# A change to a kernel

A Trainium2 kernel in raw Bass. Each change is traced through the code before it is run; then its result is given, and at the end why.

## The inputs

From the reference program:

~~~python
D_MODEL = 1024
BATCH = 1
SEQ = 256
DEPTH = 2
CHUNK = 64
Q_BLOCK = 128
HEAD_DIM = 64
A_HEADS = 4
B_HEADS = 8
C_HEADS = 8
IDX_HEADS = 4
IDX_DIM = 64
TOPK_MAX = 256
N_BRANCHES = 3
D_FF = 4 * D_MODEL
PLE_DIM = 256
ROPE_THETA = 10000.0
EPS = 1e-6
A_QK = A_HEADS * 2 * HEAD_DIM
A_V = A_HEADS * 2 * HEAD_DIM
A_WIDTH = A_V
B_WIDTH = B_HEADS * HEAD_DIM
C_WIDTH = C_HEADS * HEAD_DIM
IN_SPLITS = (A_QK, A_QK, A_V, B_WIDTH, B_WIDTH, B_WIDTH, C_WIDTH, C_WIDTH, C_WIDTH,
             IDX_HEADS * IDX_DIM, IDX_DIM, IDX_HEADS, N_BRANCHES * D_MODEL)
W_IN_COLS = (2 * A_QK + A_V + 3 * B_WIDTH + 3 * C_WIDTH + IDX_HEADS * IDX_DIM + IDX_DIM
             + IDX_HEADS + N_BRANCHES * D_MODEL)
RET_HEADS = 4
RET_DK = 128
RET_DV = 256
RET_QK = RET_HEADS * RET_DK
RET_V = RET_HEADS * RET_DV
ROPE_BASE = 10000.0
HG_HEADS = 8
HG_DK = 128
HG_DV = 128
HG_K = HG_HEADS * HG_DK
HG_V = HG_HEADS * HG_DV
HG_BLOCK = 16
SWA_HQ = 16
SWA_HKV = 4
SWA_HD = 64
SWA_WINDOW = 128
def setup_inputs(seed=0):
    out = dict(first_inputs(seed))
    for name, value in second_inputs(seed + 1).items():
        if name != "x":
            out[name + "_2"] = value
    return out
def setup_inputs(seed=0):
    import zlib
    import numpy as np
    out = dict(_drawn_inputs(seed))
    spreads = {}
    factors = {'c_q_norm': 4.73,
     'c_k_norm': 4.968,
     'ple_norm': 4.416,
     'hgrn_norm_g_2': 24.697,
     'swa_sinks_2': 31.155}
    for name, (base, spread) in spreads.items():
        noise = np.random.default_rng([zlib.crc32(name.encode()), seed]).standard_normal(out[name].shape)
        drawn = base * np.exp(spread * noise) if base else spread * noise
        out[name] = __import__('jax').numpy.asarray(drawn.astype(out[name].dtype))
    for name, factor in factors.items():
        out[name] = (out[name] * factor).astype(out[name].dtype)
    return out
~~~

## The kernel

This version passes the check below. Parts that the changes do not touch are left out, as marked.

~~~python
import math
from contextlib import ExitStack
import numpy as np
import concourse.bass as bass
from concourse import mybir
F32 = mybir.dt.float32
F32R = mybir.dt.float32r
I32 = mybir.dt.int32
ALU = mybir.AluOpType
ACT = mybir.ActivationFunctionType
AX = mybir.AxisListType.X
P = 128
S = 256
T = S // P
D = 1024
KD = D // P
HD = 64
CH = 64
NB = 512
RAW = 4
SPLIT = 3
KT = 4
TILE = KT * NB
DEPTH = 2
# ... lines 25 to 27 left out
HG_PAIR = 2 * HG_BLOCK
# ... lines 29 to 31 left out
N_EXPERTS = 8
# ... lines 33 to 59 left out
    same = (r[:, None] // HG_PAIR) == (r[None, :] // HG_PAIR)
# ... lines 61 to 76 left out
    at, n = {}, 0
    for name, a in parts.items():
        at[name] = (n, a.shape[1])
# ... lines 80 to 87 left out
def column_tiles(name, layer, rows, c0, n, role="block", block=None):
# ... lines 89 to 103 left out
            new = list(column_tiles(up, layer, KD, c, w, "up", j))
        last = late_up and j == len(blocks) - 1
# ... lines 106 to 112 left out
def block_to_turn(tiles, n):
    if n + 1 < len(tiles) and tiles[n + 1].get("before_down") and tiles[n + 1]["k"] == 0:
        return next(tile for tile in tiles if tile.get("behind_up"))
    if n + 1 < len(tiles) and tiles[n + 1].get("behind_up"):
        return None
    late = n >= 1 and tiles[n - 1]["block"] == tiles[n]["block"]
    if tiles[n]["role"] == "down" and tiles[n]["first"] and late:
        return tiles[n]
    if n + 1 < len(tiles) and tiles[n + 1]["role"] == "down" and tiles[n + 1]["first"]:
        if tiles[n + 1]["block"] != tiles[n]["block"]:
            return tiles[n + 1]
    return None
def in_two_rows(part):
    rows = [(0, 1), (1, 1), (2, 2), (4, 2), (6, 2)]
    part["tiles"][0:2] = [dict(part["tiles"][0], row=k * P, rows=r, k=k, last=k + r == KD) for k, r in rows]
    part["beside"] = {n + len(rows) - 2 if n > 1 else n: step for n, step in part["beside"].items()}
    return part
def product(use, name, of_layer, c0, n, rows=KD, **kw):
    return dict(use=use, tiles=list(column_tiles(name, of_layer, rows, c0, n)), **kw)
# ... lines 132 to 134 left out
def by_tokens(banks=None):
# ... lines 136 to 141 left out
    def add(kind, **kw):
        out.append(dict(kind=kind, **kw))
# ... lines 144 to 235 left out
def build(nc, a, out, const_at):
    stages = schedule()
    with ExitStack() as ctx:
        def sb(name, shape, dt=F32):
            return ctx.enter_context(nc.sbuf_tensor(name, [P] + shape, dt))
        def sem(name):
            return ctx.enter_context(nc.semaphore(name))
# ... lines 243 to 246 left out
        X = sb("x_residual", [T, D])
        HT = [sb(f"h_transposed_{part}", [KD, S], F32R) for part in ("high", "low")]
        YT = [sb(f"y_transposed_{part}", [KD, S], F32R) for part in ("high", "low")]
        RTR = sb("router_high_low", [KD, 2 * N_EXPERTS], F32R)
        at_projected = nc.sbuf_base
        PR = sb("projected", [T, 4992])
# ... lines 253 to 259 left out
        PT = sb("weights_transposed", [2, 384])
# ... lines 261 to 265 left out
        RSTD = sb("rsqrt", [32])
# ... lines 267 to 270 left out
        at = [0, 6 * KD, 6 * KD + DEPTH * 5 * HD, 6 * KD + DEPTH * (5 * HD + P), 6 * KD + DEPTH * (5 * HD + P + 16)]
# ... lines 272 to 293 left out
        PS = ctx.enter_context(nc.psum_tensor("banks", [P, 8, NB], F32))
# ... lines 295 to 306 left out
        LOGF = [y.rearrange("p k s -> p (k s)").rearrange("p (t d) -> p t d", t=T) for y in YT]
        operand = dict(HT=[x.rearrange("p k (t c) -> p k t c", t=T) for x in HT],
                       YT=[x.rearrange("p k (t c) -> p k t c", t=T) for x in YT],
# ... lines 310 to 315 left out
        SM = S2f[:, 0:768].rearrange("p (h k) -> p h k", h=2)
# ... lines 317 to 319 left out
        IS, ISW, EQ, GT, EQT = (S2f[:, i * 384:(i + 1) * 384] for i in range(5))
        by_tile = lambda x: (x[:, 0:P], x[:, P:3 * P])
        SQ = sb("square_sums", [T])
        ROWSUM = sb("row_sums", [T, 2])
        NEGMEAN = sb("minus_row_mean", [T])
        RX = sb("token_scale", [T])
        RXH = sb("half_token_scale", [T])
        RXQ = sb("query_token_scale", [T])
        ROUTE = PRf[:, 6464:6592].rearrange("p (t i e) -> p t i e", t=T, i=4)
        ROUTER = PRf[:, 6400:6464].rearrange("p (k e) -> p k e", k=KD)
        RT = PRf[:, 6144:6400].rearrange("p (i t e) -> p i t e", i=2, t=T)
        STATE = S1f[:, 0:1024].rearrange("p (s v) -> p s v", s=8)
        HA = S1f[:, 1024:1536].rearrange("p (b t q) -> p b t q", b=2, t=T)
        QS = S1f[:, 1536:2048].rearrange("p (b q) -> p b q", b=2)
        LAMB = PR[:, 0, 1536:1536 + DEPTH * 4 * HD].rearrange("p (l i d) -> p l i d", l=DEPTH, i=4)
        HID = PRf[:, 0:2048].rearrange("p (b t c) -> p b t c", b=2, t=T)
        SG = PRf[:, 2048:4096].rearrange("p (b t c) -> p b t c", b=2, t=T)
        HIDT = [y.rearrange("p (b k) s -> p b k s", b=2) for y in YT]
# ... lines 338 to 343 left out
        XG = [[by_feature(h.rearrange("p k s -> p (k s)")[:, 0:1024]) for h in HT],
              [by_feature(QKT_R.rearrange("p a c -> p (a c)")), by_feature(YT[1].rearrange("p k s -> p (k s)")[:, 1024:2048])]]
        XROWS = [[PR_R[:, 0, 1024:2048], PR_R[:, 1, 3648:4672]], [X_R[:, t] for t in range(T)]]
        YE = [h.rearrange("p k s -> p (k s)")[:, 1024:2048].rearrange("p (b c) -> p b c", b=2) for h in HT]
# ... lines 348 to 355 left out
        low_ready = sem("weights_low_ready")
        tile_used = sem("tile_used")
        x_high = sem("transposed_high_ready")
# ... lines 359 to 409 left out
        silu_ready = sem("silu_ready")
        xsilu_ready = sem("expert_silu_ready")
        hid_high = sem("hidden_high_ready")
        hid_low = sem("hidden_low_ready")
        xh_high = sem("expert_hidden_high_ready")
        hidden_ready = sem("hidden_ready")
        hid_turned = sem("hidden_turned")
# ... lines 417 to 449 left out
            def of(self, name):
                return self.n.get(name, 0)
            def add(self, name, k=1):
                self.n[name] = self.n.get(name, 0) + k
                return self.n[name]
        for n, st in enumerate(stages):
# ... lines 456 to 463 left out
        N_PAIRS = dict(A=4, C=4, W=8)
# ... lines 465 to 479 left out
            return next((n for n, tile in enumerate(p["tiles"]) if tile["last"] and "parts" not in p), 1)
        def second_block(p):
            return [tile for tile in p["tiles"] if tile["block"] == 1 and tile["last"]][0]
        def beside_of(p, n):
            return p.get("beside", {}).get(n, "").split(" + ") if n in p.get("beside", {}) else []
        J = D_EXP // NB
# ... lines 486 to 500 left out
        for st in stages:
# ... lines 502 to 507 left out
                for t, _, _ in turns_of(st, len(st["tiles"]) - 1):
# ... lines 509 to 517 left out
                    h += len(part["tiles"])
                for n, tile in enumerate(part["tiles"]):
# ... lines 520 to 526 left out
                    if tile["last"]:
# ... lines 528 to 546 left out
        def split_view(low, h, tile):
            if h < STATIC:
                return tile_view((WH, WL)[low], h % SPLIT, tile)
            buffer = (ring_high, ring_low)[low][(h - STATIC) % RING_SPLIT]
            return buffer[:, 0:tile["rows"] * tile["width"]].rearrange("p (k c) -> p k c", k=tile["rows"])
        def tile_view(buffer, slot, tile):
            return buffer[:, slot, 0:tile["rows"] * tile["width"]].rearrange("p (k c) -> p k c", k=tile["rows"])
        def raw_view(h, tile):
            buffer = raw[:, h % RAW] if h < STATIC else ring[(h - STATIC) % RING]
            return buffer[:, 0:tile["rows"] * tile["width"]].rearrange("p (k c) -> p k c", k=tile["rows"])
        def mlp_bank(st, tile):
            if st["use"] == "swiglu":
                return 2 * st["q"] if tile["role"] == "gate" else 2 * (1 - st["q"])
            return 2 * ((tile["block"] + st["q"]) % 2)
        def silus_before(stage):
            return sum(st["tiles"][-1]["block"] + 1 for st in stages if st["kind"] == "mlp" and st["h0"] < stage["h0"])
        static_tiles = [tile for st in stages if st["kind"] != "experts" for part in parts_of(st) for tile in part["tiles"]]
        seen = 0
        for st in stages:
# ... lines 566 to 568 left out
        block = ctx.enter_context(nc.Block())
        @block.sync
        def _(sp):
# ... lines 572 to 587 left out
            for st in stages:
                if st["kind"] == "experts":
                    def load(h, expert, done=0, first=False):
                        tile = st["tiles"][h % EXPERT]
                        src = a[tile["name"]][tile["layer"], bass.ds(expert, 1), tile["row"]:tile["row"] + tile["rows"] * P,
                                              tile["col"]:tile["col"] + tile["width"]].rearrange("e (k p) c -> p (e k) c", p=P)
                        sp.wait_ge(low_ready, STATIC + h - (RAW if first else RING) + 1 + done)
# ... lines 595 to 602 left out
            for t in range(T):
                for half in range(2):
                    cols = slice(half * NB, (half + 1) * NB)
                    sp.wait_ge(out_ready, 2 * t + half + 1)
                    sp.dma_start(out[0, t * P:(t + 1) * P, cols], X[:, t, cols]).then_inc(out_sem, 16)
            sp.wait_ge(out_sem, 16 * 2 * T)
        @block.tensor
        def _(pe):
            c = Count()
            ident = C("ident")
            def tile_products(h, tile, out_of, lhs, first, last, done=0, part=0, parts=1, tokens=None, signal=False):
                if part == 0:
                    pe.wait_ge(low_ready, h + 1 + done)
# ... lines 616 to 625 stand in the diff
                    mm.then_inc(tile_used, 1)
            entered = [0]
            def enter(n):
# ... lines 629 to 645 left out
            def turn_banks(t, banks):
                if t["source"] == "x":
                    pe.wait_ge(ident_in, 16)
                    pe.wait_ge(x_in if banks[0] < 2 else x_rest, 16)
                if t["source"] == "ple":
                    pe.wait_ge(ple_in, c.add("ple", 16))
                for b in banks:
# ... lines 653 to 658 left out
                            tr = nc.tensor.transpose(PS[:, t["banks"][b], k * P:(k + 1) * P], X[:, b // 2, col:col + P], ident)
                    for k in (2 * b, 2 * b + 1) if "tokens" not in t else ():
                        for i in range(T):
                            at = (k % 2) * S + i * P
                            tr = nc.tensor.transpose(PS[:, t["banks"][b], at:at + P],
                                                     buf[t["src"]][:, i, t["cols"][k]:t["cols"][k] + P], ident)
                    tr.then_inc(turned, 1)
                    turned_in[t["banks"][b]] = t["low"][b]
            def turn_in(st, t, banks):
                if st["kind"] == "index":
                    pe.wait_ge(qk_copied, c.of("qk"))
                elif t["source"] != "x":
                    enter(st["n"])
                turn_banks(t, banks)
# ... lines 673 to 680 left out
                tile, x = p["tiles"][n], operand[p["lhs"]]
# ... lines 682 to 689 left out
                tile_products(p["h0"] + n, tile, [PS[:, 2 * tile["pair"] + t, 0:tile["width"]] for t in range(T)],
                              lambda half, k, t: x[half][:, p.get("chunk", 0) + tile["k"] + k, t],
                              tile["k"] == 0, tile["last"], part=part, parts=parts, tokens=tokens, signal=signal)
# ... lines 693 to 705 left out
                parts = p["tiles"][n]["rows"] if at else 1
# ... lines 707 to 775 left out
            def pairs(st):
                use = st["use"]
                N = N_PAIRS[use]
# ... lines 779 to 962 left out
            def hgrn_heads(st):
# ... lines 964 to 983 left out
                def output_own(n):
# ... lines 985 to 988 left out
                    for t in range(T):
                        nc.tensor.matmul(PS[:, 6, t * P:(t + 1) * P], HA[:, n % 2, t, :],
                                         PR[:, t, 1024 + n * P:1024 + (n + 1) * P], start=t == 0, stop=True,
                                         skip_group_check=True)
                def output_earlier(n):
                    bank = 6
                    for g in range(1, blocks):
# ... lines 996 to 998 left out
                        mm = nc.tensor.matmul(PS[HG_PAIR * r:HG_PAIR * (r + 1), bank, t * P:(t + 1) * P],
                                              QS[:, n % 2, g * HG_PAIR:(g + 1) * HG_PAIR], STATE[:, (k - 1) % 8],
                                              start=False, stop=True, tile_position=(0, HG_PAIR * r),
                                              skip_group_check=True)
# ... lines 1003 to 1024 left out
            def mlp(st):
                two = st["use"] == "swiglu"
                tiles = st["tiles"]
                n_blocks = tiles[-1]["block"] + 1
                def gate_by_token(n, tokens):
                    if n == 0 and tokens == [0]:
                        by_act, by_dve = st["free"][0]
                        pe.wait_ge(act_evac, by_act)
                        pe.wait_ge(dve_evac, by_dve)
                    bank, w = mlp_bank(st, tiles[n]), tiles[n]["width"]
                    tile_products(st["h0"] + n, tiles[n], [PS[:, bank + t, 0:w] for t in range(T)],
                                  lambda part, k, t: HT[part][:, tiles[n]["k"] + k, t * P:(t + 1) * P],
                                  tiles[n]["k"] == 0, tiles[n]["last"], tokens=tokens)
                if "token_begin" in st:
                    begin_by_tokens(st["token_begin"], tiles[0:2], gate_by_token)
                for n, tile in enumerate(tiles):
                    if "token_begin" in st and n < 2:
                        continue
                    j, w = tile["block"], tile["width"]
                    bank = mlp_bank(st, tile)
                    inner = turns_of(st, n)
                    for t, banks, part in inner:
                        if part == 0:
                            turn_in(st, t, banks)
                    wait_operand(st, tile)
                    turned_block = block_to_turn(tiles, n)
                    if turned_block:
                        tb = turned_block["block"]
                        pe.wait_ge(hidden_ready, c.add("hidden"))
                        for i in range(turned_block["rows"]):
                            for t in range(T):
                                at = (i % 2) * S + t * P
                                tr = nc.tensor.transpose(PS[:, mlp_bank(st, dict(role="up", block=tb)) + i // 2, at:at + P],
                                                         HID[:, tb % 2, t, i * P:(i + 1) * P], ident)
                        tr.then_inc(hid_turned, 1)
                    if tile["role"] != "down":
                        if tile["k"] == 0:
                            if tile["role"] == "gate":
                                if j >= 1:
                                    pe.wait_ge(silu_ready, silus_before(st) + j)
                            elif j >= (1 if two else 2):
                                pe.wait_ge(hid_low, c.of("hid") + tile.get("before_down", False))
                            if j == 0 or (j == 1 and not two):
                                by_act, by_dve = st["free"][j if not two else tile["role"] == "up"]
                                pe.wait_ge(act_evac, by_act)
                                pe.wait_ge(dve_evac, by_dve)
                        out_of = [PS[:, bank + t, 0:w] for t in range(T)]
                        lhs = lambda part, k, t: HT[part][:, tile["k"] + k, t * P:(t + 1) * P]
                        first, last = tile["k"] == 0, tile["last"]
                    else:
                        if tile["first"]:
                            pe.wait_ge(hid_low, c.add("hid"))
                        out_of = [PS[:, 4 + 2 * t + tile["half"], :] for t in range(T)]
                        lhs = lambda part, k, t: HIDT[part][:, j % 2, k, t * P:(t + 1) * P]
                        first, last = j == 0, j == n_blocks - 1
                    if "token_end" in st and n >= len(tiles) - 2:
                        ends = ends + [(st["h0"] + n, tile, out_of, lhs, first, last)] if n == len(tiles) - 1 else [(st["h0"] + n, tile, out_of, lhs, first, last)]
                        if n == len(tiles) - 1:
                            for t in range(T):
                                for end in ends:
                                    tile_products(*end, tokens=[t], signal=t == 0)
                        continue
                    parts = tile["rows"] if any(part for _, _, part in inner) else 1
                    for part in range(parts):
                        for t, banks, at in inner:
                            if at == part and at:
                                turn_in(st, t, banks)
                        tile_products(st["h0"] + n, tile, out_of, lhs, first, last, part=part, parts=parts)
            def route(st):
                for t in range(T):
# ... lines 1095 to 1099 left out
                    for k in range(KD):
                        wait_low(st["turned"]["low"][2 * t + k // 4])
                        for xp in range(2):
                            mm = nc.tensor.matmul(PS[:, t, 0:16], HT[xp][:, k, t * P:(t + 1) * P], RTR[:, k, :],
                                                  start=k == 0 and xp == 0, stop=k == KD - 1 and xp == 1)
                mm.then_inc(pe_to_dve, 1)
# ... lines 1106 to 1113 left out
            def experts(st):
                pe.drain().then_inc(choice_turned, 1)
                keep_busy(6, 2)
                def gather(q, kk, bank=5):
# ... lines 1118 to 1121 left out
                    for k in range(2):
                        f = kk * 2 + k
                        for part in range(2):
                            for t in range(T):
                                mm = nc.tensor.matmul(PS[:, bank, k * S:(k + 1) * S], XROWS[part][t][:, f * P:(f + 1) * P],
# ... lines 1127 to 1152 left out
                        for n, tile in enumerate(st["tiles"]):
                            h = STATIC + e * EXPERT + n
                            j = tile["block"]
# ... lines 1156 to 1172 left out
                            turned_block = block_to_turn(st["tiles"], n)
# ... lines 1174 to 1180 left out
                            if tile["role"] != "down":
                                if tile["k"] == 0:
                                    pe.wait_ge(xh_ready, m * J + j + 1)
                                bank = par if tile["role"] == "gate" else 2 + par
# ... lines 1185 to 1204 left out
        def _(act):
# ... lines 1206 to 1245 left out
            def token_scaled(st, out_, in_, func, by=RX, scale=1.0):
                if not st.get("scaled"):
                    return nc.scalar.activation(out_, in_, func, scale=scale)
                for t in range(T):
                    i = nc.scalar.activation(out_[:, t], in_[:, t], func, scale=by[:, t:t + 1])
                return i
# ... lines 1252 to 1308 left out
                    act.wait_ge(tile_used, st["h0"])
# ... lines 1310 to 1317 left out
                tile = p["tiles"][n]
                if not tile["last"] or p["use"] not in ("copy", "gate", "raw", "ple_gate"):
# ... lines 1320 to 1322 left out
                act.wait_ge(tile_used, p["h0"] + n + 1)
# ... lines 1324 to 1360 left out
            def pairs(st):
                use = st["use"]
                N = N_PAIRS[use]
# ... lines 1364 to 1485 left out
            def hgrn_heads(st):
                def copy_keys_values(n):
# ... lines 1488 to 1492 left out
                    nc.scalar.activation(KV[:, n % 2, 4:7], PS[:, 2:5, P:2 * P], ACT.Copy).then_inc(kv_copied, 1)
                def take_output(n):
                    act.wait_ge(state_used, c.of("state") + (n + 1) * 7)
                    nc.scalar.activation(YH[:, :, n * P:(n + 1) * P],
                                         PS[:, 6, 0:S].rearrange("p (t d) -> p t d", t=T),
                                         ACT.Copy).then_inc(hg_out_read, 1)
# ... lines 1499 to 1514 left out
            def mlp(st):
                two = st["use"] == "swiglu"
                if "token_begin" in st:
                    copy_turned(st["token_begin"], [0, 1])
                    split_to(st["h0"] + SPLIT)
                    copy_turned(st["token_begin"], [2, 3])
                for n, tile in enumerate(st["tiles"]):
                    h, j, w = st["h0"] + n, tile["block"], tile["width"]
                    turns(st, n, [False])
                    turned_block = block_to_turn(st["tiles"], n)
                    if turned_block:
                        k, tb = turned_block["rows"], turned_block["block"]
                        bank = mlp_bank(st, dict(role="up", block=tb))
                        act.wait_ge(hid_turned, c.add("hid"))
                        nc.scalar.activation(HIDT[0][:, tb % 2, 0:k].rearrange("p k s -> p (k s)"),
                                             PS[:, bank:bank + 2].rearrange("p b c -> p (b c)")[:, 0:k * S],
                                             ACT.Copy).then_inc(hid_high, 1)
                    split_to(h + SPLIT)
                    enter(st)
                    turns(st, n, [True])
# ... lines 1535 to 1540 left out
                    if tile["role"] == "gate" and tile["last"]:
                        act.wait_ge(tile_used, h + 1)
                        bank = mlp_bank(st, tile)
                        nc.scalar.activation(SG[:, j % 2, :, 0:w], PS[:, bank:bank + 2, 0:w], ACT.Silu).then_inc(silu_ready, 1)
                    if not two and tile["role"] == "up" and tile["last"]:
                        act.wait_ge(tile_used, h + 1)
                        bank = mlp_bank(st, tile)
                        token_scaled(st, SG[:, j % 2], PS[:, bank:bank + 2],
                                     ACT.Relu).then_inc(silu_ready, 1)
                split_to(st["h0"] + len(st["tiles"]) + SPLIT - 1)
            def route(st):
                act.dma_start(ROUTER, a["moe_router_2"][0].rearrange("(k p) e -> p k e", p=P)).then_inc(router_in, 16)
                high_part(STATIC, st["expert_tiles"][0])
                def rows(t):
                    nc.scalar.activation(XROWS[0][t], X[:, t], ACT.Copy)
                    nc.scalar.activation(MERGED[:, t], X[:, t], ACT.Copy, scale=ALPHA).then_inc(rows_high, 1)
# ... lines 1557 to 1566 left out
            def experts(st):
                def gather(q, kk, bank=5):
                    act.wait_ge(gathered, q * 4 + kk + 1)
                    for e in range(2):
                        cp = nc.scalar.activation(XG[e][0][:, 2 * kk:2 * kk + 2],
                                                  PS[:, bank].rearrange("p (k e s) -> p e k s", k=2, e=2)[:, e], ACT.Copy)
                    cp.then_inc(gathered_high, 1)
                def copy_choice(q, half):
                    act.wait_ge(choice_turned, q + 2)
                    nc.scalar.activation(CHOICET[:, half].rearrange("p e t s -> p (e t s)"), PS[:, 5],
                                         ACT.Copy).then_inc(choice_copied, 1)
                act.wait_ge(passes_ready, 1)
                passes = act.value_load(NPASS[0:1, 0:1], min_val=1, max_val=T)
                with act.Fori(0, passes) as i:
                    for kk, bank in enumerate((5, 6, 7, 4)):
                        gather(i * PAIRS, kk, bank)
                    high_part(STATIC + 2, st["tiles"][2], (i * (PASS // RING), i * PASS))
                    for e in range(N_EXPERTS):
                        m = i * N_EXPERTS + e
                        for n, tile in enumerate(st["tiles"]):
                            h, j = e * EXPERT + n, tile["block"]
# ... lines 1588 to 1593 left out
                            turned_block = block_to_turn(st["tiles"], n)
# ... lines 1595 to 1601 left out
                                high_part(STATIC + ahead, st["tiles"][ahead % EXPERT], (i * (PASS // RING), i * PASS))
                            if tile["role"] == "gate" and tile["last"]:
# ... lines 1604 to 1623 left out
        def _(dve):
# ... lines 1625 to 1713 left out
            def tables():
                dve.wait_ge(act_to_dve, c.add("act_to_dve"))
                for l in range(DEPTH):
                    v.tensor_tensor(LAM[:, l, 0:1], LAME[:, l, 1:2], LAME[:, l, 0:1], ALU.subtract)
# ... lines 1718 to 1720 left out
            def norm_scale(st, n):
                if st.get("norm") and n == 0:
                    dve.wait_ge(squares, c.add("squares"))
                    v.tensor_copy(STAT[:, 0:T], SQ[:])
                    rsqrt(T, D)
                    v.tensor_copy(RX[:], RSTD[:, 0:T])
                    v.tensor_scalar(RXH[:], RSTD[:, 0:T], 0.5, None, ALU.mult)
                    v.tensor_scalar(RXQ[:], RSTD[:, 0:T], SCALE, None, ALU.mult)
                    dve.drain().then_inc(scale_ready, 1)
            def low_turned(t, banks):
                high, low = buf[t["dst"]]
                flat = lambda x, b: x[:, 2 * b:2 * b + 2].rearrange("p k s -> p (k s)")
                for b in banks:
                    bank = t["banks"][b]
                    dve.wait_ge(x_high, t["low"][b])
                    if "tokens" in t:
                        part = lambda x: x[:, 4 * (b % 2):4 * (b % 2) + 4, b // 2 * P:(b // 2 + 1) * P]
                        v.tensor_tensor(part(low), PS[:, bank].rearrange("p (k c) -> p k c", k=4), part(high).bitcast(F32),
                                        ALU.subtract).then_inc(x_low, 1)
                    elif t["half"]:
                        v.scalar_tensor_tensor(out=flat(low, b), in0=PS[:, bank], scalar=0.5, in1=flat(high, b).bitcast(F32),
                                               op0=ALU.mult, op1=ALU.subtract).then_inc(x_low, 1)
                    elif t["gain"] is None:
                        v.tensor_tensor(flat(low, b), PS[:, bank], flat(high, b).bitcast(F32),
                                        ALU.subtract).then_inc(x_low, 1)
                    else:
                        for k in (2 * b, 2 * b + 1):
                            i = v.scalar_tensor_tensor(out=low[:, k], in0=PS[:, bank, (k % 2) * S:(k % 2 + 1) * S],
                                                       scalar=gain_col(t["gain"], k), in1=high[:, k].bitcast(F32),
                                                       op0=ALU.mult, op1=ALU.subtract)
                        i.then_inc(x_low, 1)
            def low_given(g, n, col):
                high, low = (x[:, g["first"] + n] for x in operand[g["dst"]])
                dve.wait_ge(x_high, g["low"][n])
                v.tensor_tensor(low, PS[:, 7, col:col + S].rearrange("p (t c) -> p t c", t=T), high.bitcast(F32),
                                ALU.subtract).then_inc(x_low, 1)
# ... lines 1757 to 1761 left out
            def turns(p, n, inside):
# ... lines 1763 to 1777 left out
                tile, use = p["tiles"][n], p["use"]
                if not tile["last"] or use in ("gate", "raw"):
# ... lines 1780 to 1788 left out
                dve.wait_ge(tile_used, p["h0"] + n + 1)
# ... lines 1790 to 1808 left out
                    v.scalar_tensor_tensor(out=X[:, :, cs], in0=X[:, :, cs], scalar=p["alpha"], in1=ps,
                                           op0=ALU.mult, op1=ALU.add).then_inc(dve_evac, 1)
# ... lines 1811 to 1833 left out
                    tile = p["tiles"][n]
                    cols = slice(tile["block"] * NB, (tile["block"] + 1) * NB)
                    def add(t):
                        if t == 0:
                            dve.wait_ge(token_full, c.add("token", 2))
                        else:
                            dve.wait_ge(tile_used, p["h0"] + n + 1)
                        i = v.scalar_tensor_tensor(out=X[:, t, cols], in0=X[:, t, cols], scalar=p["alpha"],
                                                   in1=PS[:, 2 * tile["pair"] + t], op0=ALU.mult, op1=ALU.add)
                        if t == 1:
                            i.then_inc(dve_evac, 1)
                        stats(t, 1)
# ... lines 1846 to 1915 left out
                    dve.wait_ge(act_evac, st["tiles"][0]["free"][0])
# ... lines 1917 to 1928 left out
                        dve.wait_ge(act_evac, st["tiles"][3]["evacs"][0])
# ... lines 1930 to 2054 left out
            def pairs(st):
                use = st["use"]
                N = N_PAIRS[use]
# ... lines 2058 to 2309 left out
            def mlp(st):
                two = st["use"] == "swiglu"
                if "token_begin" in st:
                    layer_norm_second(st["token_begin"], lambda: split_to(st["h0"] + SPLIT - 1))
                def add_token(t):
                    for k in range(2):
                        cols = slice(k * NB, (k + 1) * NB)
                        if t == 0:
                            dve.wait_ge(token_full, c.add("token"))
                        else:
                            dve.wait_ge(tile_used, st["h0"] + len(st["tiles"]) - 1 + k)
                        v.scalar_tensor_tensor(out=X[:, t, cols], in0=X[:, t, cols], scalar=st["alpha"],
                                               in1=PS[:, 4 + 2 * t + k], op0=ALU.mult, op1=ALU.add)
                        stats(t, k)
                def add_half(k):
                    cols = slice(k * NB, (k + 1) * NB)
                    dve.wait_ge(tile_used, st["h0"] + len(st["tiles"]) - 1 + k)
                    for t in range(T):
                        v.scalar_tensor_tensor(out=X[:, t, cols], in0=X[:, t, cols], scalar=st["alpha"],
                                               in1=PS[:, 4 + 2 * t + k], op0=ALU.mult, op1=ALU.add)
                    if st.get("source"):
                        dve.drain().then_inc(source_ready, 1)
                for n, tile in enumerate(st["tiles"]):
                    if n == len(st["tiles"]) - 1 and "token_end" in st:
                        layer_norm_first(st["token_end"], add_token)
                        break
                    if n == len(st["tiles"]) - 1:
                        add_half(0)
                    if n or "ln" not in st:
                        turns(st, n, [False])
                    h, j, w = st["h0"] + n, tile["block"], tile["width"]
                    bank = mlp_bank(st, tile)
                    turned_block = block_to_turn(st["tiles"], n)
                    if turned_block:
                        k, tb = turned_block["rows"], turned_block["block"]
                        from_bank = mlp_bank(st, dict(role="up", block=tb))
                        flat = lambda x: x[:, tb % 2, 0:k].rearrange("p k s -> p (k s)")
                        dve.wait_ge(hid_high, c.add("hid"))
                        v.tensor_tensor(flat(HIDT[1]), PS[:, from_bank:from_bank + 2].rearrange("p b c -> p (b c)")[:, 0:k * S],
                                        flat(HIDT[0]).bitcast(F32), ALU.subtract).then_inc(hid_low, 1)
                    split_to(h + SPLIT)
                    enter(st)
                    turns(st, n, [True])
                    norm_scale(st, n)
                    if tile["role"] == "up" and tile["last"]:
                        dve.wait_ge(silu_ready, c.add("silu"))
                        other = SG[:, j % 2, :, 0:w]
                        if two:
                            dve.wait_ge(tile_used, h + 1)
                            other = PS[:, bank:bank + 2, 0:w]
                        v.tensor_tensor(HID[:, j % 2, :, 0:w], SG[:, j % 2, :, 0:w], other, ALU.mult).then_inc(hidden_ready, 1)
                if "token_end" not in st:
                    split_to(st["h0"] + len(st["tiles"]) + SPLIT - 1)
                    add_half(1)
            def route(st):
                L = ROUTE[:, :, 0, 0:8]
                layer_norm_second(st["token_begin"], lambda: None)
                enter(st)
                def low_rows(t):
                    dve.wait_ge(rows_high, t + 1)
                    v.tensor_tensor(XROWS[1][t], X[:, t], XROWS[0][t].bitcast(F32), ALU.subtract).then_inc(rows_low, 1)
# ... lines 2371 to 2376 left out
                for t in range(T):
                    sq = lambda x: x.rearrange("p (a b) -> p a b", a=8)
                    other = ROUTE[:, t, 0, 0:8].unsqueeze(1).broadcast_to([P, 8, 8])
                    own = ROUTE[:, t, 0, 0:8].unsqueeze(2).broadcast_to([P, 8, 8])
                    v.tensor_tensor(sq(RT[:, 0, t]), other, own, ALU.is_gt)
                    v.tensor_tensor(sq(RT[:, 1, t]), other, own, ALU.is_equal)
# ... lines 2383 to 2404 left out
            def experts(st):
# ... lines 2406 to 2408 left out
                def choose(m, q):
                    dve.wait_ge(choice_turned, q + 1)
                    for e in range(2):
                        at = (m + e) % (T * N_EXPERTS)
# ... lines 2413 to 2450 left out
                    low_part(STATIC + 1, st["tiles"][1], i * PASS)
                    gather(i * PAIRS, 2, bank=7)
                    gather(i * PAIRS, 3, bank=4)
                    low_part(STATIC + 2, st["tiles"][2], i * PASS)
# ... lines 2455 to 2544 left out
~~~

## The check

Each version is built for the chip and then run in the instruction-level simulator with its race detector on. The run must end, and the outputs must be finite and agree with the reference within bounds. A version can fail by a data race, a semaphore race, a deadlock, NaN or inf, wrong values, a read of memory that it has not written, or a refusal by the build. The simulator fills memory that was never written with NaN and refuses most reads of bytes that still belong to an earlier tile. The race detector takes semaphore waits and drains, with what follows from them, as order. Queue order serves between TensorE's matmuls and transposes, except in the row-tile case below; on another engine it does not order a compute instruction's write after an earlier compute instruction's read, whatever the distance. It also counts as data races, when nothing orders them, two engines on one PSUM bank and 32-partition quadrant, reads included; two matmuls from different row tiles of one tiling mode into one bank and quadrant; and two Pool instructions in which different Q7 cores both read or both write the same 16 partitions, the cores being counted from each operand's start partition. A wait on an engine's compute instruction covers its earlier compute instructions. Most reads of SBUF or PSUM bytes last written under another tensor's name are refused, padding included.

## Change 1, to the kernel above

~~~diff
--- before.py
+++ after.py
@@ -616,10 +616,10 @@
                 high, low = split_view(0, h, tile), split_view(1, h, tile)
                 for k in range(part * tile["rows"] // parts, (part + 1) * tile["rows"] // parts):
                     begin, end = first and k == 0, last and k == tile["rows"] - 1
-                    for t in range(len(out_of)) if tokens is None else tokens:
-                        nc.tensor.matmul(out_of[t], lhs(0, k, t), high[:, k], start=begin, stop=False)
-                        nc.tensor.matmul(out_of[t], lhs(0, k, t), low[:, k], start=False, stop=False)
-                        mm = nc.tensor.matmul(out_of[t], lhs(1, k, t), high[:, k], start=False, stop=end)
+                    for x_part, w_part in ((0, high), (0, low), (1, high)):
+                        begins, ends = begin and x_part == 0 and w_part is high, end and x_part == 1
+                        for t in range(len(out_of)) if tokens is None else tokens:
+                            mm = nc.tensor.matmul(out_of[t], lhs(x_part, k, t), w_part[:, k], start=begins, stop=ends)
                 if signal:
                     mm.then_inc(token_full, 1)
                 elif part == parts - 1 and tokens != [0]:
~~~

### Trace

1. The diff has one hunk, inside `tile_products` on the TensorE queue. The loop order per `k` changes from token-outer, three products inner, to product-outer, token-inner. It touches the PSUM outputs `out_of[t]`, the stationary operands `lhs(0|1, k, t)`, the moving operands `high[:, k]` and `low[:, k]`, the start and stop flags, and the name `mm` that carries `token_full` or `tile_used`. No buffer, semaphore or shape is new.

2. Set of products. Before, for each `t`: (lhs0, high), (lhs0, low), (lhs1, high). After: the tuple `((0, high), (0, low), (1, high))` with `lhs(x_part, k, t)` and `w_part[:, k]` gives the same three for each `t`. For T=2 and one `k` the order becomes hh t0, hh t1, hl t0, hl t1, lh t0, lh t1. Per output bank the order hh, hl, lh is unchanged, so each fp32 sum has the same sequence of addends.

3. Flags. `begins = begin and x_part == 0 and w_part is high`. Is `is high` reliable? `high` is the object bound by `high, low = split_view(...)` and the tuple holds that same object, so identity is true for the first and third entries; `x_part == 0` removes the third. `w_part is high` is false for `low`, a separate return of `split_view(1, h, tile)`. So start is set once per `t`, on the hh product of the first `k`, as before. `begin` is `first and k == 0`, a Python bool. `ends = end and x_part == 1` is true on lh only, as before.

4. Do starts at interleaved groups clear each other's bits? The Trainium skill's PSUM page says `first_mm` clears the bits of the whole 2 KiB bank over the quadrants written. With the new order the start for t1 is issued between hh t0 and hl t0, so two groups are open together. Their addresses decide it. `gate_by_token` and `mlp` use `PS[:, bank + t, 0:w]`; down tiles use `PS[:, 4 + 2 * t + tile["half"], :]`, so banks 4 and 6 or 5 and 7; the product path uses `PS[:, 2 * tile["pair"] + t, 0:tile["width"]]`. Each `t` has its own bank in all three. The t1 start clears only its bank. The expert calls lie in lines left out and their `out_of` is not printed; the printed part there names `bank = par if gate else 2 + par`, a single bank per role in each expert and block.

5. Expert calls: is `out_of` possibly of length one? Then `for t in range(len(out_of))` is one trip and the sequence is identical to the old. If it held two halves of the down product with different `high` views, `lhs(x_part, k, t)` and `high[:, k]` are still those of the old body. If two entries shared one bank, the old body would also issue a t1 start after t0's first `k` and before its second, clearing t0's bits at k=0; so a shared bank with start in both would already lose sums over multiple `k`. With one row in a tile and several tiles the same holds across tiles. The new order therefore introduces no overlap not already present, save for the case of a group with a single `k`, which the printed lines do not show.

6. Closure over names: `lhs` lambdas take `(half, k, t)` or `(part, k, t)`; `part` inside the lambda is its own parameter. The new names `x_part` and `w_part` do not collide with `part` used in the `range` and in `part == parts - 1`.

7. Semaphore signals. `mm` is now the last matmul of the last `k`: lh for the last `t`. With `tokens is None`, that is lh t1, the same instruction as before. With `tokens=[0]` or `[t]`, it is lh for that token. `token_full` with `signal=t == 0` hence follows every t0 product. `tile_used` on `part == parts - 1` marks the end of reads of `high` and `low`; the TensorE page says matmuls complete in program order, so earlier products are covered.

8. Waits before reads. `pe.wait_ge(low_ready, h + 1 + done)` at `part == 0` is ahead of the loop and unmoved. Does any operand wait lie between the tokens? None lies in the replaced body; the waits for `HT` or `HIDT` halves, such as `pe.wait_ge(hid_low, c.add("hid"))`, precede the call. Turns inside a tile run between `part` values, with whole `k` ranges, so the transposes see the same boundary.

9. Bank conflicts: t1's first write now comes two products earlier. The free waits, `pe.wait_ge(act_evac, by_act)` and `pe.wait_ge(dve_evac, by_dve)`, precede the call for both banks, as does `silu_ready`. For `tokens=[0]` only bank t0 is written, so the split by token keeps its own order.

10. Weighing: sums, flags and signals match per bank. The riskiest new access is the t1 start while t0's group is open within a `k`; it closes on `PS[:, bank + t, 0:w]`, separate banks. The residue is the unprinted expert `out_of`. The forecast is a pass.

Verdict before the run: it passes the check (chance of passing: 94 in 100).

### Result

The version passed the check. It also gave the right result on a Trainium2 chip.

## Why change 1 passed

A near version failed with a data race:

~~~text
PsumBankConflict: PSUM bank conflict (core 0): PE WRITE(banks) and the earlier PE WRITE(banks) both use PSUM bank 1, partitions 0-31, and nothing orders them: the earlier instruction is PE instruction #15 and engine PE is only synchronized with PE instructions through #8. PSUM collision: two Tensor Engine matmuls from different row tiles (stationary operands at SBUF partitions 64 and 0, tiling mode 64x128) write the same PSUM bank quadrant (partitions 0-127 and 0-127) without ordering. The PE array runs different row tiles of one tiling mode concurrently; on trn2 this is NRT error 1004 (PSUM_COLLISION) at 4 or more fp32 columns per matmul and silently wrong sums at 1-2 columns.
[cut]
~~~

From that version to this one (the hunks that bear on the fault; 11 others are left out):

~~~diff
--- before.py
+++ after.py
@@ -618,17 +617,8 @@
                 for k in range(part * tile["rows"] // parts, (part + 1) * tile["rows"] // parts):
                     begin, end = first and k == 0, last and k == tile["rows"] - 1
-                    if tokens is None and len(out_of) == 2:
-                        for i, (x_part, w_part) in enumerate(((0, high), (0, low), (1, high))):
-                            for turn in range(2):
-                                for r in range(2):
-                                    t, rows = (turn + r) % 2, slice(r * P // 2, (r + 1) * P // 2)
-                                    mm = nc.tensor.matmul(out_of[t], lhs(x_part, k, t)[rows], w_part[rows, k],
-                                                          start=begin and i == 0 and turn == 0,
-                                                          stop=end and i == 2 and turn == 1)
-                        continue
-                    for t in range(len(out_of)) if tokens is None else tokens:
-                        nc.tensor.matmul(out_of[t], lhs(0, k, t), high[:, k], start=begin, stop=False)
-                        nc.tensor.matmul(out_of[t], lhs(0, k, t), low[:, k], start=False, stop=False)
-                        mm = nc.tensor.matmul(out_of[t], lhs(1, k, t), high[:, k], start=False, stop=end)
+                    for x_part, w_part in ((0, high), (0, low), (1, high)):
+                        begins, ends = begin and x_part == 0 and w_part is high, end and x_part == 1
+                        for t in range(len(out_of)) if tokens is None else tokens:
+                            mm = nc.tensor.matmul(out_of[t], lhs(x_part, k, t), w_part[:, k], start=begins, stop=ends)
                 if signal:
                     mm.then_inc(token_full, 1)
~~~

The change only reorders products. For each `k` it issues high·high, high·low and low·high for both tokens in turn, where the old body finished one token first.

The easiest break is a start flag issued while the other token's group is open. The PSUM page says a `first_mm` matmul clears the written bits of its whole bank in the quadrants it writes. In the printed non-expert calls each token has its own bank: `PS[:, bank + t, 0:w]`, `PS[:, 2 * tile["pair"] + t, 0:tile["width"]]`, and `PS[:, 4 + 2 * t + tile["half"], :]`. The line `begins, ends = begin and x_part == 0 and w_part is high, end and x_part == 1` gives one start per token, on its first product.

The second place is row tiles. The near version also alternated tokens, but cut the contraction with `lhs(x_part, k, t)[rows]` and `w_part[rows, k]`. Its message names stationary operands at partitions 64 and 0, mode 64x128, both writing bank 1 with nothing ordering them. This version passes `lhs(x_part, k, t), w_part[:, k]` uncut, so consecutive writes to one bank are not from different row tiles, and queue order serves, as the check states. The last `mm` is still the last product, so `tile_used` and `token_full` cover all earlier ones.

The trace in hindsight. Steps 3, 4 and 7 decided it: one start per token, separate banks, and the signal on the last product. Step 9 looked at bank conflicts only through the free waits and did not raise row tiles, the near version's fault; the uncut operands close that. Step 5 rested on expert calls that are left out and closed on a comparison with the old body; the pass settles that doubt for the simulator and, by the reported run, the result on the chip.

To carry over. When matmuls of two accumulation groups, each with its own start, are interleaved, check that the groups do not share a bank and quadrant, that start falls once on each group's first product, and that operands are not cut into row tiles writing one bank and quadrant without order.
